# Reordered finish of the last up-projection pair: value convolution, gating, stores and the handoff to the down projection

A Trainium2 kernel in raw Bass, reviewed for correctness before it was run.

## The reference

~~~python
import math
import jax, jax.numpy as jnp
from jax import lax
import numpy as np
D_MODEL = 1024
BATCH = 1
SEQ = 1024
DEPTH = 1
GLA_HEADS = 4
GLA_DK = 128
GLA_DV = 256
GLA_GATE_RANK = 16
GLA_TAU = 16.0
GLA_CHUNK = 64
MLA_HEADS = 8
MLA_Q_RANK = 384
MLA_KV_RANK = 256
MLA_NOPE = 128
MLA_ROPE = 64
MLA_V = 128
ROPE_THETA = 10000.0
ATTN_BLOCK = 128
D_FF = 2816
CONV_WIDTH = 3
DN_ALPHA = (2.0 * DEPTH) ** 0.25
DN_BETA = (8.0 * DEPTH) ** -0.25
LN_EPS = 1e-5
RMS_EPS = 1e-6
IN_SPLITS = (
    GLA_HEADS * GLA_DK,
    GLA_HEADS * GLA_DK,
    GLA_HEADS * GLA_DV,
    GLA_GATE_RANK,
    GLA_HEADS * GLA_DV,
    MLA_Q_RANK,
    MLA_KV_RANK,
    MLA_ROPE,
    D_MODEL,
    D_MODEL,
)
D_IN = sum(IN_SPLITS)
kernel_name = "hybrid_gla_mla_convffn_deepnorm"
def _rmsnorm(x, g):
    xf = x.astype(jnp.float32)
    y = xf * lax.rsqrt(jnp.mean(xf * xf, axis=-1, keepdims=True) + RMS_EPS)
    return (y * g.astype(jnp.float32)).astype(x.dtype)
def _layernorm(x, g, b):
    xf = x.astype(jnp.float32)
    mu = jnp.mean(xf, axis=-1, keepdims=True)
    xc = xf - mu
    var = jnp.mean(xc * xc, axis=-1, keepdims=True)
    y = xc * lax.rsqrt(var + LN_EPS) * g.astype(jnp.float32) + b.astype(jnp.float32)
    return y.astype(x.dtype)
def _rope_tables(positions):
    half = MLA_ROPE // 2
    inv_freq = ROPE_THETA ** (-jnp.arange(half, dtype=jnp.float32) / half)
    ang = positions.astype(jnp.float32)[..., None] * inv_freq
    return jnp.cos(ang), jnp.sin(ang)
def _rope(x, cos, sin):
    half = MLA_ROPE // 2
    xf = x.astype(jnp.float32)
    x1, x2 = xf[..., :half], xf[..., half:]
    out = jnp.concatenate([x1 * cos - x2 * sin, x2 * cos + x1 * sin], axis=-1)
    return out.astype(x.dtype)
def _gla_chunked(q, k, v, log_a):
    B, S, H, DK = q.shape
    DV = v.shape[-1]
    C = GLA_CHUNK
    N = S // C
    def chunk(t):
        return t.astype(jnp.float32).reshape(B, N, C, H, t.shape[-1]).transpose(1, 0, 3, 2, 4)
    qc = chunk(q) * (DK ** -0.5)
    kc = chunk(k)
    vc = chunk(v)
    b = jnp.cumsum(chunk(log_a), axis=3)
    b_last = b[:, :, :, -1:, :]
    q_in = qc * jnp.exp(b)
    k_in = kc * jnp.exp(-b)
    k_st = kc * jnp.exp(b_last - b)
    decay = jnp.exp(b_last[:, :, :, 0, :])
    causal = jnp.tril(jnp.ones((C, C), dtype=bool))
    att = jnp.einsum('nbhid,nbhjd->nbhij', q_in, k_in)
    att = jnp.where(causal, att, 0.0)
    o_intra = jnp.einsum('nbhij,nbhjv->nbhiv', att, vc)
    def step(state, inp):
        q_n, k_n, v_n, d_n = inp
        o_n = jnp.einsum('bhid,bhdv->bhiv', q_n, state)
        state = state * d_n[..., None] + jnp.einsum('bhjd,bhjv->bhdv', k_n, v_n)
        return state, o_n
    s0 = jnp.zeros((B, H, DK, DV), jnp.float32)
    _, o_inter = lax.scan(step, s0, (q_in, k_st, vc, decay))
    o = o_intra + o_inter
    return o.transpose(1, 0, 3, 2, 4).reshape(B, S, H, DV)
def _mla_attention(q_nope, q_rope, k_nope, k_rope, v):
    B, S, H, _ = q_nope.shape
    nblk = S // ATTN_BLOCK
    scale = (MLA_NOPE + MLA_ROPE) ** -0.5
    key_pos = jnp.arange(S)
    def blocks(t):
        return t.reshape((B, nblk, ATTN_BLOCK) + t.shape[2:]).swapaxes(0, 1)
    def attend(args):
        qn, qr, blk = args
        s = (jnp.einsum('bqhd,bkhd->bhqk', qn, k_nope)
             + jnp.einsum('bqhr,bkr->bhqk', qr, k_rope)).astype(jnp.float32) * scale
        q_pos = blk * ATTN_BLOCK + jnp.arange(ATTN_BLOCK)
        mask = key_pos[None, :] <= q_pos[:, None]
        s = jnp.where(mask, s, -jnp.inf)
        p = jax.nn.softmax(s, axis=-1).astype(v.dtype)
        return jnp.einsum('bhqk,bkhv->bqhv', p, v)
    out = lax.map(attend, (blocks(q_nope), blocks(q_rope), jnp.arange(nblk)))
    return out.swapaxes(0, 1).reshape(B, S, H * MLA_V)
def setup_inputs(seed: int = 0) -> dict:
    key = jax.random.key(seed)
    ks = jax.random.split(key, 24)
    f32 = jnp.float32
    L = DEPTH
    def w(k, shape, fan_in, scale=1.0):
        return jax.random.normal(k, shape, f32) * (scale * fan_in ** -0.5)
    def gain(k, shape):
        return 1.0 + 0.02 * jax.random.normal(k, shape, f32)
    def bias(k, shape):
        return 0.02 * jax.random.normal(k, shape, f32)
    x = jax.random.normal(ks[0], (BATCH, SEQ, D_MODEL), f32)
    offs = jax.random.randint(ks[1], (BATCH, 1), 0, 4096, dtype=jnp.int32)
    positions = (offs + jnp.arange(SEQ, dtype=jnp.int32)[None, :]).astype(jnp.int32)
    return {
        "x": x,
        "positions": positions,
        "w_in": w(ks[2], (L, D_MODEL, D_IN), D_MODEL),
        "gla_w_gate_up": w(ks[3], (L, GLA_GATE_RANK, GLA_HEADS * GLA_DK), GLA_GATE_RANK),
        "gla_b_gate": bias(ks[4], (L, GLA_HEADS * GLA_DK)),
        "gla_norm_g": gain(ks[5], (L, GLA_DV)),
        "w_gla_o": w(ks[6], (L, GLA_HEADS * GLA_DV, D_MODEL), GLA_HEADS * GLA_DV),
        "mla_q_norm_g": gain(ks[7], (L, MLA_Q_RANK)),
        "mla_w_uq": w(ks[8], (L, MLA_Q_RANK, MLA_HEADS * (MLA_NOPE + MLA_ROPE)), MLA_Q_RANK),
        "mla_kv_norm_g": gain(ks[9], (L, MLA_KV_RANK)),
        "mla_w_ukv": w(ks[10], (L, MLA_KV_RANK, MLA_HEADS * (MLA_NOPE + MLA_V)), MLA_KV_RANK),
        "w_mla_o": w(ks[11], (L, MLA_HEADS * MLA_V, D_MODEL), MLA_HEADS * MLA_V),
        "w_out": w(ks[12], (L, D_MODEL, D_MODEL), D_MODEL, DN_BETA),
        "ln1_g": gain(ks[13], (L, D_MODEL)),
        "ln1_b": bias(ks[14], (L, D_MODEL)),
        "w_up": w(ks[15], (L, D_MODEL, 2 * D_FF), D_MODEL),
        "conv_w": w(ks[16], (L, CONV_WIDTH, 2 * D_FF), CONV_WIDTH),
        "conv_b": bias(ks[17], (L, 2 * D_FF)),
        "w_down": w(ks[18], (L, D_FF, D_MODEL), D_FF, DN_BETA),
        "ln2_g": gain(ks[19], (L, D_MODEL)),
        "ln2_b": bias(ks[20], (L, D_MODEL)),
    }
def reference(x, positions, w_in, gla_w_gate_up, gla_b_gate, gla_norm_g, w_gla_o,
              mla_q_norm_g, mla_w_uq, mla_kv_norm_g, mla_w_ukv, w_mla_o, w_out,
              ln1_g, ln1_b, w_up, conv_w, conv_b, w_down, ln2_g, ln2_b):
    B, S, D = x.shape
    offsets = []
    acc = 0
    for n in IN_SPLITS[:-1]:
        acc += n
        offsets.append(acc)
    cos, sin = _rope_tables(positions)
    cos_h, sin_h = cos[:, :, None, :], sin[:, :, None, :]
    h = x
    for l in range(DEPTH):
        proj = h @ w_in[l]
        (g_q, g_k, g_v, g_r, g_og, m_cq, m_ckv, m_kr, gate_a, gate_b) = jnp.split(proj, offsets, axis=-1)
        gate_logit = (g_r @ gla_w_gate_up[l] + gla_b_gate[l]).astype(jnp.float32)
        log_a = jax.nn.log_sigmoid(gate_logit) / GLA_TAU
        o = _gla_chunked(g_q.reshape(B, S, GLA_HEADS, GLA_DK),
                         g_k.reshape(B, S, GLA_HEADS, GLA_DK),
                         g_v.reshape(B, S, GLA_HEADS, GLA_DV),
                         log_a.reshape(B, S, GLA_HEADS, GLA_DK)).astype(h.dtype)
        o = _rmsnorm(o, gla_norm_g[l]).reshape(B, S, GLA_HEADS * GLA_DV)
        y_gla = (o * jax.nn.silu(g_og)) @ w_gla_o[l]
        c_q = _rmsnorm(m_cq, mla_q_norm_g[l])
        q = (c_q @ mla_w_uq[l]).reshape(B, S, MLA_HEADS, MLA_NOPE + MLA_ROPE)
        q_nope = q[..., :MLA_NOPE]
        q_rope = _rope(q[..., MLA_NOPE:], cos_h, sin_h)
        c_kv = _rmsnorm(m_ckv, mla_kv_norm_g[l])
        kv = (c_kv @ mla_w_ukv[l]).reshape(B, S, MLA_HEADS, MLA_NOPE + MLA_V)
        k_nope = kv[..., :MLA_NOPE]
        v = kv[..., MLA_NOPE:]
        k_rope = _rope(m_kr, cos, sin)
        y_mla = _mla_attention(q_nope, q_rope, k_nope, k_rope, v) @ w_mla_o[l]
        mixed = (jax.nn.sigmoid(gate_a) * y_gla + jax.nn.sigmoid(gate_b) * y_mla) @ w_out[l]
        h = _layernorm(DN_ALPHA * h + mixed, ln1_g[l], ln1_b[l])
        u = h @ w_up[l]
        u = lax.conv_general_dilated(
            u, conv_w[l][:, None, :].astype(u.dtype), window_strides=(1,),
            padding=[(CONV_WIDTH - 1, 0)],
            dimension_numbers=('NWC', 'WIO', 'NWC'),
            feature_group_count=2 * D_FF) + conv_b[l]
        u_gate, u_val = u[..., :D_FF], u[..., D_FF:]
        f = (jax.nn.silu(u_gate) * u_val) @ w_down[l]
        h = _layernorm(DN_ALPHA * h + f, ln2_g[l], ln2_b[l])
    return h
_drawn_inputs = setup_inputs
def setup_inputs(seed=0):
    import zlib
    import numpy as np
    out = dict(_drawn_inputs(seed))
    spreads = {}
    factors = {'gla_w_gate_up': 3.326,
     'gla_b_gate': 21.68,
     'gla_norm_g': 43.037,
     'mla_q_norm_g': 8.0,
     'mla_kv_norm_g': 8.0,
     'ln1_b': 2.749,
     'conv_b': 6.995,
     'ln2_g': 8.036,
     'ln2_b': 8.359}
    for name, (base, spread) in spreads.items():
        noise = np.random.default_rng([zlib.crc32(name.encode()), seed]).standard_normal(out[name].shape)
        drawn = base * np.exp(spread * noise) if base else spread * noise
        out[name] = __import__('jax').numpy.asarray(drawn.astype(out[name].dtype))
    for name, factor in factors.items():
        out[name] = (out[name] * factor).astype(out[name].dtype)
    return out
~~~

## The kernel before

This version passed the check below.

Parts that the change does not touch are left out, as marked.

~~~python
from contextlib import ExitStack
import concourse.bass as bass
from concourse import mybir
F32 = mybir.dt.float32
F32R = mybir.dt.float32r
I32 = mybir.dt.int32
ALU = mybir.AluOpType
ACT = mybir.ActivationFunctionType
AX = mybir.AxisListType.X
P = 128
HALF = 512
D, S = 1024, 1024
KT, TT = D // P, S // P
GH, DK, DV, RANK, TAU, CHUNK = 4, 128, 256, 16, 16.0, 64
MH, QR, KR, NOPE, ROPE, MV = 8, 384, 256, 128, 64, 128
QKT, KVT = QR // P, KR // P
DFF = 2816
FT = DFF // P
HR = ROPE // 2
THETA = 10000.0
ALPHA = 2.0 ** 0.25
LN_EPS, RMS_EPS = 1e-5, 1e-6
ATT_SCALE = (NOPE + ROPE) ** -0.5
C_Q = 0
C_K = C_Q + GH * DK
C_V = C_K + GH * DK
C_R = C_V + GH * DV
C_OG = C_R + RANK
C_CQ = C_OG + GH * DV
C_KR = C_CQ + QR + KR
C_GA = C_KR + ROPE
C_GB = C_GA + D
CW = QR + KR + ROPE
LAT = [(0, 240), (240, 240), (480, CW - 480)]
CHUNKS = S // CHUNK
PI = 3.141592653589793
# ... lines 37 to 45 left out
def block_kernel(nc, x, positions, w_in, gla_w_gate_up, gla_b_gate, gla_norm_g, w_gla_o, mla_q_norm_g,
# ... lines 47 to 49 left out
    with ctx:
        def sem(name):
            return ctx.enter_context(nc.semaphore(name))
        def dram(name, shape):
            return nc.dram_tensor(name, shape, F32, kind="Internal").ap()
        psum_all = ctx.enter_context(nc.psum_tensor("psum_all", [P, 8 * HALF], F32))
# ... lines 56 to 67 left out
        KB = 1024
        base = 16512
        RSZ = 92 * KB
# ... lines 71 to 131 left out
        OT_AT = [0, 1, 6, 7, 4, 5, 2, 3]
        OT_ORDER = [0, 1, 4, 5, 2, 3, 6, 7]
# ... lines 134 to 194 left out
        QK = KT // 2
# ... lines 196 to 274 left out
        WOUT = [(th, dh, part) for th in range(2) for dh in range(2) for part in ((1, 0) if th and dh else (0, 1))]
# ... lines 276 to 292 left out
        PAIRS = FT // 2
        PRODUCTS = 14 * PAIRS
        OPERANDS = ("A11", "A12", "S1", "S4", "S2", "S3", "A22")
# ... lines 296 to 304 left out
        def moving(k):
            return ((b11_hi, b11_lo), (b21_hi, b21_lo), (t1_hi, t1_lo), (b22_hi, b22_lo),
                    (t2_hi, t2_lo), (t3_hi, t3_lo), (t4_hi, t4_lo))[k]
        def up_bank(u, c):
            return psum[4 * u + c]
        w_landed = [sem("w_landed0"), sem("w_landed1")]
# ... lines 311 to 379 left out
        PARAMS = 11
# ... lines 381 to 406 left out
        STEPS = MH * TT
        FILL = {0: 0, 1: 1, 4: 2, 5: 3}
        def fill(h, qb):
            return h + 1 < MH and qb in FILL
        EARLY = {57: 0, 58: 1, 59: 2, 60: 3, 61: 4, 62: 6, 64: 5}
        early = list(EARLY.values())
        LASTG = {"r": 1, "og": 3, "v": 3, "qk": 3, "gb": 3, "ga": 3, "glao": 3}
# ... lines 414 to 435 left out
        FOUR = range(4)
        T_DVE = [(what, k) for k in range(KT) for what in ("affine", "h_lo")]
# ... lines 438 to 441 left out
        T_ACT = [("r11", k) for k in FOUR] + [("h_hi", k) for k in FOUR]
# ... lines 443 to 451 left out
        T_ORDER = (0, 4, 1, 5, 6, 7, 2, 3)
# ... lines 453 to 459 left out
        def _(sp):
            def vv_load(h):
                if h >= 2:
                    sp.wait_ge(sm["pv_mm"], 2 * (h - 1))
                for p in range(2):
                    sp.dma_start(vv[h % 2][p][:, :, :].bitcast(F32), d_v[p].rearrange("(t p) (h c) -> h p t c", p=P, h=MH)[h]).then_inc(vv_in[h % 2], 16)
            for t in range(TT):
                sp.dma_start(x_tok[t][:, :], x[0, t * P:(t + 1) * P, :]).then_inc(tile_in[t], 16)
            def slot_load(n):
                name, k, c, parts = slots[n]
                if name[0] == "mla":
                    at = 0
                    for what, src in parts:
                        kk = QKT if what == "q" else KVT
                        dst = w_raw[n % 2][:, at * P:(at + kk) * P].rearrange("p (k c) -> p k c", k=kk)
                        sp.dma_start(dst, src).then_inc(w_landed[wbuf(n)], 16)
                        at += kk
                else:
                    for c0, cc, src in parts:
                        sp.dma_start(raw(n, k, c)[:, :, c0:c0 + cc], src).then_inc(w_landed[wbuf(n)], 16)
            for n in range(down0):
                if n >= 2:
                    sp.wait_ge(w_split, n - 1)
                slot_load(n)
                if slots[n][0] == ("mla", 1):
                    for g in range(2 * TT):
                        t, q2 = divmod(g, 2)
                        sp.wait_ge(*ev_at[gid[("va", t, q2)]])
                        for p in range(2):
                            sp.dma_start(d_v[p][t * P:(t + 1) * P, q2 * HALF:(q2 + 1) * HALF], v_st[g % 3][p][:, :].bitcast(F32)).then_inc(v_out[g % 3], 16)
                    for i in range(3):
                        sp.wait_ge(v_out[i], 32 * len(range(i, 2 * TT, 3)))
                    vv_load(0)
                    vv_load(1)
                if n - 2 in heads_v:
                    vv_load(heads_v[n - 2])
            def up_load(m, u, value):
                i = 2 * m + u
                at = w_raw[u][:, value * 2 * HALF:(value + 1) * 2 * HALF].rearrange("p (k c) -> p k c", k=KT)
                c0 = value * DFF + i * P
                sp.dma_start(at, wup[:, :, c0:c0 + P]).then_inc((upv_in if value else upg_in)[u], 16)
            def f_store(m, u, half):
                sp.wait_ge(sm["f_ok"], 4 * m + 2 * u + half + 1)
                sp.dma_start(d_f[2 * m + u, :, half * HALF:(half + 1) * HALF], up_g[u][half][:, :]).then_inc(f_out[u], 16)
            def f_load(q):
                sp.dma_start(f_raw[q % 8][:, :], d_f[q % FT]).then_inc(tile_in[q % 8], 16)
            for u in range(2):
                sp.wait_ge(w_split, down0 - 1 if wbuf(down0 - 2) == u else down0)
                up_load(0, u, 0)
                up_load(0, u, 1)
            for t in range(TT):
                sp.wait_ge(sm["ln_n"], t + 1)
                sp.dma_start(d_h[t * P:(t + 1) * P, :], h_tok[:, t, :]).then_inc(sm["h_stored"], 16)
            for m in range(PAIRS):
                if m + 1 < PAIRS:
                    for u in range(2):
                        sp.wait_ge(sm["s_ok"], 8 * m + (5, 8)[u])
                        up_load(m + 1, u, 0)
                if m >= 1:
                    for u in range(2):
                        for half in range(2):
                            f_store(m - 1, u, half)
                if m + 1 < PAIRS:
                    for u in range(2):
                        sp.wait_ge(sm["up_w"], 14 * m + 13 + u)
                        up_load(m + 1, u, 1)
            sp.wait_ge(sm["up_w"], PRODUCTS)
            slot_load(down0)
            slot_load(down0 + 1)
            sp.wait_ge(sm["up_mm"], PRODUCTS - 10)
            for u in range(2):
                sp.wait_ge(f_out[u], 32 * (PAIRS - 1))
            for q in range(8):
                f_load(q)
            for u in range(2):
                for half in range(2):
                    f_store(PAIRS - 1, u, half)
            for i in range(FT):
                if i >= 2:
                    sp.wait_ge(w_split, down0 + i - 1)
                    slot_load(down0 + i)
                for q in (2 * i + 8, 2 * i + 9):
                    if q >= 2 * FT:
                        continue
                    if q == FT - 2:
                        for u in range(2):
                            sp.wait_ge(f_out[u], 32 * PAIRS)
                    sp.wait_ge(sm["fs_lo"], q - 7)
                    f_load(q)
            sp.wait_ge(sm["ln2_end"], 2)
            sp.dma_start(out[0, (TT - 1) * P:, HALF:D], z_tok[:, TT - 1, HALF:D]).then_inc(sm["out_stored"], 16)
        @block.gpsimd
        def _(pool):
            ms = Chain(pool, consts)
            ms.done(nc.gpsimd.memset(zero_col[:, :], 0.0))
            ms.done(nc.gpsimd.memset(ident[:, :], 1.0))
            ms.done(nc.gpsimd.memset(mask_gla[:, :], 1.0))
            ms.wait()
            ms.done(nc.gpsimd.affine_select(ident[:, :], ident[:, :], pattern=[[-1, P]], compare_op=ALU.is_equal,
                                            fill=0.0, base=0, channel_multiplier=1))
            ms.done(nc.gpsimd.affine_select(mask_gla[:, :], mask_gla[:, :], pattern=[[1, P]], compare_op=ALU.is_ge,
                                            fill=0.0, base=0, channel_multiplier=-1))
            ms.wait()
            ms.done(nc.gpsimd.memset(mask_gla[0:CHUNK, CHUNK:P], 0.0))
            ms.done(nc.gpsimd.memset(ones64[:, :], 1.0))
# ... lines 565 to 567 left out
            def split_part(n, part, parts):
# ... lines 569 to 572 left out
                if part == 0:
                    pool.wait_ge(w_landed[b], landed_value[n])
                    if n >= down0 and n < down0 + 2:
                        pool.wait_ge(sm["up_mm"], PRODUCTS - 4 if n == down0 else PRODUCTS)
                    elif n >= 2:
                        pool.wait_ge(*used_at(n - 2))
                wc.done(nc.gpsimd.tensor_copy(w_hi[b][:, w], w_raw[b][:, w]))
                wc.wait()
                low = nc.gpsimd.tensor_tensor(w_lo[b][:, w], w_raw[b][:, w], w_hi[b][:, w].bitcast(F32), ALU.subtract)
                if part == parts - 1:
# ... lines 583 to 598 left out
            ms.done(nc.gpsimd.memset(mask_att[:, S - P:S], 0.0))
            ms.wait()
            nc.gpsimd.affine_select(mask_att[:, S - P:S], mask_att[:, S - P:S], pattern=[[-1, P]], compare_op=ALU.is_ge,
                                    fill=1e30, base=0, channel_multiplier=1).then_inc(sm["mask_ok"], 1)
# ... lines 603 to 616 left out
            def up_low(g):
                pool.wait_ge(sm["up_hi"], g + 1)
                nc.gpsimd.tensor_tensor(ring(g, True), operand(g), ring(g).bitcast(F32), ALU.subtract).then_inc(sm["up_w"], 1)
            def w_sum(dst, a, b, op):
                nc.gpsimd.tensor_tensor(dst[:, :], a, b, op).then_inc(sm["s_ok"], 1)
            for m in range(PAIRS):
                g0 = 14 * m
# ... lines 624 to 641 left out
            for t in range(TT - 1):
                pool.wait_ge(sm["ln2_g"], t + 1)
                nc.gpsimd.tensor_tensor(z_tok[:, t, :], z_tok[:, t, :], ln2_bt[:, :], ALU.add).then_inc(sm["ln2_ok"], 1)
        @block.tensor
        def _(pe):
# ... lines 647 to 1022 left out
            for i in range(2):
                for t in (1, 2, 3, 5, 6, 7):
                    if i == 0 and t in (1, 5):
                        pe.wait_ge(sm["f_ok"], 4 * PAIRS - (2 if t == 1 else 0))
                    down(i, t)
            for i in range(2, FT - 2):
# ... lines 1029 to 1036 left out
        def _(ve):
            vc = Chain(ve, vs)
            def op(ins):
                vc.done(ins)
                vc.wait()
            def split_lo(lo, src, hi, s_=None):
                return nc.vector.tensor_tensor(lo, src, hi.bitcast(F32), ALU.subtract)
            V = nc.vector
# ... lines 1045 to 1052 left out
            ve.wait_ge(sm["par_mm"], 1)
            V.tensor_copy(cw[:, :, :], psum[7][:, 0:8 * FT].rearrange("p (a b) -> p a b", a=4)).then_inc(sm["par_ok"], 1)
            V.tensor_scalar(lat_g[:, 0:QKT], lat_g[:, 0:QKT], -ATT_SCALE, None, ALU.mult).then_inc(sm["par_ok"], 1)
            n_sig = [0]
# ... lines 1057 to 1062 left out
            def gate_sums(h):
                ve.wait_ge(sm["gate_l"], h + 1)
                op(V.scalar_tensor_tensor(gb_n[:, :], gb_b[:, :], 0.0, gb_e[:, :], ALU.min, ALU.subtract))
                for c in range(CHUNKS):
                    cc = slice(c * CHUNK, (c + 1) * CHUNK)
                    vc.done(V.tensor_tensor_scan(gb_b[:, cc], ones64[:, :], gb_n[:, cc], 0.0, ALU.mult, ALU.add))
                vc.wait()
                b3 = gb_b[:, :].rearrange("p (c i) -> p c i", i=CHUNK)
                n3 = gb_n[:, :].rearrange("p (c i) -> p c i", i=CHUNK)
                op(V.tensor_copy(b_last[:, :], b3[:, :, CHUNK - 1]))
                V.tensor_tensor(n3, b_last[:, :].unsqueeze(2).broadcast_to((P, CHUNKS, CHUNK)), b3, ALU.subtract).then_inc(sm["gate_scan"], 1)
            def prep(h):
# ... lines 1075 to 1077 left out
                vc.done(V.tensor_tensor(k_in[:, :], k_raw[:, :], gb_b[:, :], ALU.mult))
                vc.wait()
                op(V.tensor_tensor(k_raw[:, :], k_raw[:, :], gb_n[:, :], ALU.mult))
                q4v = q_raw[:, :].rearrange("p (t c i) -> p t c i", c=2, i=CHUNK)
# ... lines 1082 to 1099 left out
            def state_up(h, t):
# ... lines 1101 to 1104 left out
                else:
                    ve.wait_ge(sm["st_ev"], i)
                    V.scalar_tensor_tensor(state[:, :], state[:, :], dec2[:, t:t + 1], psum[6][:, 0:DV], ALU.mult, ALU.add).then_inc(sm["st_ev"], 1)
            gate_sums(0)
            prep(0)
            for j in range(4):
                og_group(0, j)
            for h in range(GH):
# ... lines 1113 to 1117 left out
                ve.wait_ge(sm["o_ev"], TT * (h + 1))
                V.tensor_scalar(rs, ss, 1.0 / DV, RMS_EPS, ALU.mult, ALU.add).then_inc(sm["norm_v"], 1)
                ve.wait_ge(sm["norm_s"], h + 1)
                op(V.reciprocal(rs, rs))
# ... lines 1122 to 1153 left out
            MAGIC = 12582912.0
# ... lines 1155 to 1177 left out
            vc.done(V.tensor_scalar(rq, rq, 1.0 / QR, RMS_EPS, ALU.mult, ALU.add))
            V.tensor_scalar(rk, rk, 1.0 / KR, RMS_EPS, ALU.mult, ALU.add).then_inc(sm["lat_v"], 1)
            ve.wait_ge(sm["lat_s"], 1)
            op(V.reciprocal(small[:, 16:32], small[:, 16:32]))
            vc.done(V.tensor_tensor(c_tok[:, :, 0:QR], c_tok[:, :, 0:QR], rq.unsqueeze(2).broadcast_to((P, TT, QR)), ALU.mult))
            V.tensor_tensor(c_tok[:, :, QR:QR + KR], c_tok[:, :, QR:QR + KR], rk.unsqueeze(2).broadcast_to((P, TT, KR)), ALU.mult).then_inc(sm["lat_ok"], 1)
            def rotate(x1, x2, cs, sn, r1, r2, t1, t2, last_read):
                vc.done(V.tensor_tensor(t1, x1, cs, ALU.mult))
                vc.done(V.tensor_tensor(t2, x2, sn, ALU.mult))
                vc.wait()
                op(V.tensor_tensor(r1, t1, t2, ALU.subtract))
                vc.done(V.tensor_tensor(t1, x2, cs, ALU.mult))
# ... lines 1190 to 1194 left out
            def chain_read(ins):
                vc.done(ins)
                vc.wait()
            rotate(c_tok[:, :, kr0:kr0 + HR], c_tok[:, :, kr0 + HR:kr0 + ROPE], cos[:, :, :], sin[:, :, :],
                   kst3[:, :, 0:HR], kst3[:, :, HR:ROPE], rtmp[:, :, :], rtmp2[:, :, :], chain_read)
# ... lines 1200 to 1209 left out
            def pj_low(h, j):
                u = 4 * (h - 1) + j
                ve.wait_ge(sm["pj_hi"], u + 1)
                dst, hs = (qT, kT)[j // 2][h % 2], slice(j % 2 * HALF, (j % 2 + 1) * HALF)
                split_lo(dst[1][:, hs], psum[7], dst[0][:, hs]).then_inc(sm["pj_lo"], 1)
            h3 = (P, MH, HR)
            for t in range(TT + 2):
                if t < TT:
# ... lines 1218 to 1221 left out
                    R_ = qr_rot[t % 2]
# ... lines 1223 to 1234 left out
                else:
                    for j in (2 * (t - TT), 2 * (t - TT) + 1):
                        ve.wait_ge(sm["p0_hi"], j + 1)
                        dst, hs = (qT, kT)[j // 2][0], slice(j % 2 * HALF, (j % 2 + 1) * HALF)
                        split_lo(dst[1][:, hs], bank(("p0", j)), dst[0][:, hs]).then_inc(ev_v, 1)
            ve.wait_ge(sm["mask_ok"], 1)
            for s in range(STEPS + 2):
# ... lines 1242 to 1276 left out
            for g in range(17):
                if g < 16:
# ... lines 1279 to 1283 left out
                    ve.wait_ge(sm["mo_ev"], g + 1)
                    V.tensor_tensor(mx[g % 2][:, :], mx[g % 2][:, :], mm_st[g % 2][:, :], ALU.add).then_inc(sm["mix_ok"], 1)
                if g >= 1:
                    f, hs = (g - 1) // 2, slice((g - 1) % 2 * HALF, ((g - 1) % 2 + 1) * HALF)
# ... lines 1288 to 1291 left out
            def row_var(stats, mvt, rst, t, sem_v):
                vc.wait()
                op(V.bn_aggr(mvt[:, t, :], stats[:, t, :]))
                V.tensor_scalar(rst[:, t, 0:1], mvt[:, t, 1:2], LN_EPS, None, ALU.add).then_inc(sem_v, 1)
            def row_scale(mvt, rst, t, sem_s, sem_r):
                ve.wait_ge(sem_s, t + 1)
                op(V.reciprocal(rst[:, t, 1:2], rst[:, t, 0:1]))
                V.scalar_tensor_tensor(rst[:, t, 2:3], mvt[:, t, 0:1], -1.0, rst[:, t, 1:2], ALU.mult, ALU.mult).then_inc(sem_r, 1)
            def rows_low(k):
# ... lines 1301 to 1303 left out
                else:
                    ve.wait_ge(sm["hT_mm"], k + 1)
                V.tensor_scalar(bk, bk, ln_cols[:, 0, k:k + 1], ln_cols[:, 1, k:k + 1], ALU.mult, ALU.add).then_inc(sm["t_dve"], 1)
                ve.wait_ge(*act_made("h_hi", k))
                lo, hi = (b11_lo, b11_hi) if k < QK else (b21_lo, b21_hi)
                split_lo(lo[:, k % QK, :], bk, hi[:, k % QK, :]).then_inc(sm["t_dve"], 1)
            def out_rows(th, dh):
                for t in range(4 * th, 4 * th + 4):
# ... lines 1312 to 1314 left out
                    ve.wait_ge(sm["wo_mm"], n + 1)
                    V.scalar_tensor_tensor(h_tok[:, t, c], h_tok[:, t, c], ALPHA, psum[4 * (1 - dh) + t % 4], ALU.mult, ALU.add).then_inc(sm["wo_ev"], 1)
                    ve.wait_ge(sm["wo_ev"], n + 1)
                    row_stats(h_tok, bst, t, dh)
# ... lines 1319 to 1348 left out
            def t2_part(j):
                ve.wait_ge(*dve_made("t3_lo", j))
                V.scalar_tensor_tensor(psum[T2_BANK[j]], psum[T2_BANK[j]], ln_cols[:, 1, j:j + 1], r11[:, j, :],
                                       ALU.add, ALU.add).then_inc(sm["t_dve"], 1)
            def t2_low(j):
                ve.wait_ge(*act_made("t2_hi", j))
# ... lines 1355 to 1378 left out
            for j in range(QK):
                t4_low(j)
            def taps(dst, out_ap, b0, half, fcol):
                c0 = b0 * HALF + half * HALF
                lo = 1 if half == 0 else 0
                op(V.scalar_tensor_tensor(dst[:, lo:HALF], psum_all[:, c0 + lo - 1:c0 + HALF - 1], cw[:, 1, fcol:fcol + 1],
                                          dst[:, lo:HALF], ALU.mult, ALU.add))
                lo = 2 if half == 0 else 0
                if half == 0 and out_ap is not dst:
                    vc.done(V.tensor_copy(out_ap[:, 0:lo], dst[:, 0:lo]))
                return V.scalar_tensor_tensor(out_ap[:, lo:HALF], psum_all[:, c0 + lo - 2:c0 + HALF - 2], cw[:, 0, fcol:fcol + 1],
                                              dst[:, lo:HALF], ALU.mult, ALU.add)
            def gate_conv(m, u, half):
                ve.wait_ge(sm["g_id"], 4 * m + 2 * half + u + 1)
                dst = up_g[u][half][:, :]
                taps(dst, dst, 4 * u, half, 2 * m + u).then_inc(sm["g_c"], 1)
            def value_conv(m, u, half):
                i = 4 * m + 2 * u + half
                ve.wait_ge(sm["v_id"], i + 1)
                scratch = up_bank(u, 1)
                if i:
                    ve.wait_ge(sm["f_ok"], i)
                taps(up_v[half][:, :], scratch, 4 * u + 2, half, FT + 2 * m + u).then_inc(sm["v_c"], 1)
                ve.wait_ge(sm["v_c"], i + 1)
                vc.wait()
                ve.wait_ge(sm["g_si"], 4 * m + 2 * half + u + 1)
                V.tensor_tensor(up_g[u][half][:, :], up_g[u][half][:, :], scratch, ALU.mult).then_inc(sm["f_ok"], 1)
            def add_u2(m, u):
                ve.wait_ge(sm["up_mm"], 14 * m + 9 + u)
                ve.wait_ge(sm["snap"], 4 * m + u + 3)
                V.tensor_tensor(u2_sb[u][:, :], up_bank(u, 3), p1_sb[u][:, :], ALU.add).then_inc(sm["u_sum"], 1)
                ve.wait_ge(sm["u_sum"], 6 * m + 2 * u + 1)
                V.tensor_tensor(up_bank(u, 1), up_bank(u, 1), u2_sb[u][:, :], ALU.add).then_inc(sm["u_sum"], 1)
            def add_u3(m, u):
                ve.wait_ge(sm["up_mm"], 14 * m + 11 + u)
                op(V.tensor_tensor(up_bank(u, 2), up_bank(u, 2), u2_sb[u][:, :], ALU.add))
                V.tensor_tensor(up_bank(u, 3), up_bank(u, 2), p5_sb[u][:, :], ALU.add).then_inc(sm["u_sum"], 1)
            def f_low(i):
                for k in range(2):
                    ve.wait_ge(sm["fs_hi"], 2 * i + k + 1)
                    split_lo(f_part(i, k)[1][:, :], f_raw[(2 * i + k) % 8][:, :], f_part(i, k)[0][:, :]).then_inc(sm["fs_lo"], 1)
            for m in range(PAIRS):
                gate_conv(m, 0, 0)
                gate_conv(m, 1, 0)
                add_u2(m, 0)
                gate_conv(m, 0, 1)
                add_u2(m, 1)
                add_u3(m, 0)
                gate_conv(m, 1, 1)
                add_u3(m, 1)
                if m == PAIRS - 1:
                    f_low(0)
                for u in range(2):
                    for half in range(2):
                        value_conv(m, u, half)
            for i in range(FT):
                dh, kk = divmod(i, FT // 2)
                if i:
                    f_low(i)
                if 2 <= i < 2 + TT:
                    t = i - 2
                    ve.wait_ge(ln_in, 32)
                    ve.wait_ge(row_in[t], 32)
                    op(V.tensor_tensor(z_tok[:, t, :], z_tok[:, t, :], ln1_gt[:, :], ALU.mult))
                    vc.done(V.tensor_tensor(z_tok[:, t, :], z_tok[:, t, :], ln1_bt[:, :], ALU.add))
                if i == FT // 2:
                    vc.wait()
                    for t in range(TT):
                        ve.wait_ge(sm["dn_mm"], t + 1)
                        V.scalar_tensor_tensor(z_tok[:, t, 0:HALF], z_tok[:, t, 0:HALF], ALPHA, psum[t], ALU.mult, ALU.add).then_inc(sm["dn_ev"], 1)
                    ve.wait_ge(sm["dn_ev"], TT)
                    for t in range(TT):
                        row_stats(z_tok, bst2, t, 0)
            ve.wait_ge(ln_in, 64)
            for t in range(TT + 2):
                if t < TT:
                    ve.wait_ge(sm["dn_mm"], TT + t + 1)
                    V.scalar_tensor_tensor(z_tok[:, t, HALF:D], z_tok[:, t, HALF:D], ALPHA, psum[t], ALU.mult, ALU.add).then_inc(sm["dn_ev"], 1)
                    ve.wait_ge(sm["dn_ev"], TT + t + 1)
                    row_stats(z_tok, bst2, t, 1)
# ... lines 1459 to 1468 left out
            for g in range(2):
                c = slice(g * HALF, (g + 1) * HALF)
                vc.wait(vc.n - 1 + g)
                V.tensor_tensor(z_tok[:, TT - 1, c], z_tok[:, TT - 1, c], ln2_bt[:, c], ALU.add).then_inc(sm["ln2_end"], 1)
        @block.scalar
        def _(ac):
            A = nc.scalar
            sc = Chain(ac, as_)
            def op(ins):
                sc.done(ins)
                sc.wait()
            for k in range(3):
                ac.dma_start(cw_rows[:, k, :], conv_w[0, k].rearrange("(j p) -> j p", p=P)).then_inc(par_landed, 16)
# ... lines 1482 to 1505 left out
            def og_group(h, j):
# ... lines 1507 to 1509 left out
                sig_users.append(ev_at[gid[("og", h, j)]])
            def gate_group(kind, dst):
                name, c, j = kind
                u = stage()
# ... lines 1514 to 1517 left out
                stored[u % 2] += 16
                ac.dma_start(dst[f * P:(f + 1) * P, j % 2 * HALF:(j % 2 + 1) * HALF], sig[u % 2][:, :]).then_inc(sig_st[u % 2], 16)
                sig_users.append((sig_st[u % 2], stored[u % 2]))
            def v_group(h, j):
                A.copy(v_tok[h % 2][:, 2 * j:2 * j + 2, :], got(("v", h, j)).rearrange("p (a b) -> p a b", a=2)).then_inc(ev_a, 1)
            def gates(h):
# ... lines 1524 to 1526 left out
                for half in range(2):
                    hs = slice(half * HALF, (half + 1) * HALF)
                    sc.done(A.activation(gb_b[:, hs], psum[4 + half], ACT.Identity, bias=b_gate[:, h:h + 1]))
                    sc.done(A.activation(gb_e[:, hs], psum[4 + half], ACT.Abs, bias=b_gate[:, h:h + 1]))
                sc.wait()
                op(A.activation(gb_e[:, :], gb_e[:, :], ACT.Exp, scale=-1.0))
                A.activation(gb_e[:, :], gb_e[:, :], ACT.Ln, bias=1.0).then_inc(sm["gate_l"], 1)
                ac.wait_ge(sm["gate_scan"], h + 1)
                sc.done(A.activation(gb_e[:, :], gb_b[:, :], ACT.Exp, scale=1.0 / TAU))
                sc.done(A.activation(gb_n[:, :], gb_n[:, :], ACT.Exp, scale=1.0 / TAU))
                sc.done(A.activation(dec[:, :], b_last[:, :], ACT.Exp, scale=1.0 / TAU))
                A.activation(gb_b[:, :], gb_b[:, :], ACT.Exp, scale=-1.0 / TAU).then_inc(sm["gate_exp"], 1)
            def op_load(k):
                ac.dma_start(oT_raw[:, OT_AT[k], :], d_og[k * P:(k + 1) * P, :]).then_inc(op_in[k], 16)
            def qk_groups(h):
                for j in range(4):
                    dst, hs = (q_raw, k_raw)[j // 2], slice(j % 2 * HALF, (j % 2 + 1) * HALF)
                    A.copy(dst[:, hs], got(("qk", h, j))).then_inc(ev_a, 1)
            for half in range(2):
                A.copy(rT[:, half * HALF:(half + 1) * HALF], got(("r", half))[0:RANK, :]).then_inc(ev_a, 1)
# ... lines 1547 to 1552 left out
            for h in range(GH):
# ... lines 1554 to 1559 left out
                for t in range(TT):
# ... lines 1561 to 1572 left out
                    sc.done(A.copy(o_tok[:, t, :], psum[5][:, 0:DV]))
                    sc.wait()
                    A.activation(sq_junk[:, :], o_tok[:, t, :], ACT.Square, accum_out=small[:, t:t + 1]).then_inc(sm["o_ev"], 1)
                if last_head:
# ... lines 1577 to 1648 left out
            for c in range(QKT + KVT):
                for half in range(2):
                    A.activation(cT_hi[:, c, half * HALF:(half + 1) * HALF], got(("cT", c, half)), ACT.Copy, scale=lat_g[:, c:c + 1]).then_inc(sm["hi_ok"], 1)
            for m in range(2):
                for half in range(2):
# ... lines 1654 to 1712 left out
            for s in range(STEPS + 3):
# ... lines 1714 to 1725 left out
                if s < STEPS:
# ... lines 1727 to 1732 left out
                    A.activation(p_sb[s % 3][:, 0:w], psum_all[:, (s % 2) * S:(s % 2) * S + w], ACT.Exp, bias=nbias[:, s % 2:s % 2 + 1],
                                 scale=-1.0, accum_out=psums[:, s % 2:s % 2 + 1]).then_inc(sm["p_exp"], 1)
                if fill(h, qb):
                    pj_high(h + 1, FILL[qb])
# ... lines 1737 to 1765 left out
            def row_norms(rows, rst, t, names, first=0, last=TT):
# ... lines 1767 to 1770 left out
                if t > first:
                    ac.wait_ge(r_, t)
                    A.activation(rows[:, t - 1, :], rows[:, t - 1, :], ACT.Identity, bias=rst[:, t - 1, 2:3], scale=rst[:, t - 1, 1:2]).then_inc(n_, 1)
            def up_high(g):
                m, k, u = g // 14, g % 14 // 2, g % 2
# ... lines 1776 to 1779 left out
                else:
                    ac.wait_ge(sm["up_mm"], g - 7)
                if k in (0, 1):
                    ac.wait_ge(upg_in[u], 16 * (m + 1))
# ... lines 1784 to 1792 left out
            for k in range(QK):
                bk = psum[4 + k]
                ac.wait_ge(sm["hT_mm"], k + 1)
                A.activation(r11[:, k, :], bk, ACT.Copy, scale=ln_cols[:, 0, k:k + 1]).then_inc(sm["t_act"], 1)
            for k in range(QK):
                ac.wait_ge(*dve_made("affine", k))
# ... lines 1799 to 1804 left out
                A.copy(r21[:, k, :], bk).then_inc(sm["t_act"], 1)
                A.copy(b21_hi[:, k, :], bk).then_inc(sm["t_act"], 1)
            def snap1(m, u):
                if m:
                    ac.wait_ge(sm["u_sum"], 6 * m - 5 + 2 * u)
                ac.wait_ge(sm["up_mm"], 14 * m + u + 1)
                A.copy(p1_sb[u][:, :], up_bank(u, 0)).then_inc(sm["snap"], 1)
            def snap5(m, u):
                if m:
                    ac.wait_ge(sm["u_sum"], 6 * m - 1 + u)
                ac.wait_ge(sm["up_mm"], 14 * m + 5 + u)
                A.copy(p5_sb[u][:, :], up_bank(u, 1)).then_inc(sm["snap"], 1)
            def gate_id(m, u, half):
                if half:
                    ac.wait_ge(sm["u_sum"], 6 * m + 2 * u + 2)
                else:
                    ac.wait_ge(sm["up_mm"], 14 * m + 3 + u)
                if m:
                    ac.wait_ge(f_out[u], 32 * m)
                fc = 2 * m + u
                A.activation(up_g[u][half][:, :], up_bank(u, half), ACT.Identity, bias=cw[:, 3, fc:fc + 1], scale=cw[:, 2, fc:fc + 1]).then_inc(sm["g_id"], 1)
            def gate_silu(m, u, half):
                ac.wait_ge(sm["g_c"], 4 * m + 2 * half + u + 1)
                A.activation(up_g[u][half][:, :], up_g[u][half][:, :], ACT.Silu).then_inc(sm["g_si"], 1)
            def value_id(m, u, half):
                i = 4 * m + 2 * u + half
                ac.wait_ge(sm["up_mm"], 14 * m + 13 + u)
                if i >= 2:
                    ac.wait_ge(sm["v_c"], i - 1)
                fc = FT + 2 * m + u
                A.activation(up_v[half][:, :], up_bank(u, 2 + half), ACT.Identity, bias=cw[:, 3, fc:fc + 1], scale=cw[:, 2, fc:fc + 1]).then_inc(sm["v_id"], 1)
            def r12_part(j):
                ac.wait_ge(sm["hT_mm"], KT + 1 + T_ORDER.index(j))
                A.activation(r12[:, j, :], psum[T1_BANK[j]], ACT.Identity, bias=ln_cols[:, 1, j:j + 1],
                             scale=ln_cols[:, 0, j:j + 1]).then_inc(sm["t_act"], 1)
            def b22_part(j):
                k = QK + j
                bk = psum[T2_BANK[j]]
                ac.wait_ge(sm["hT_mm"], KT + 1 + T_ORDER.index(k))
                op(A.activation(bk, bk, ACT.Identity, bias=ln_cols[:, 1, k:k + 1], scale=ln_cols[:, 0, k:k + 1]))
                A.copy(b22_hi[:, j, :], bk).then_inc(sm["t_act"], 1)
            def t1_high(j):
                ac.wait_ge(*dve_made("t1", j))
                A.copy(t1_hi[:, j, :], psum[T1_BANK[j]]).then_inc(sm["t_act"], 1)
            def t3_high(j):
                ac.wait_ge(*dve_made("t3", j))
                A.copy(t3_hi[:, j, :], psum[T2_BANK[j]]).then_inc(sm["t_act"], 1)
            def t2_high(j):
                ac.wait_ge(*dve_made("t2", j))
# ... lines 1854 to 1897 left out
            for m in range(PAIRS):
                for k in range(14):
                    g = 14 * m + k
                    if g >= 5 and g + 7 < PRODUCTS:
                        up_high(g + 7)
                    if k == 0 and m:
                        value_id(m - 1, 1, 0)
                        value_id(m - 1, 1, 1)
                    if k in (1, 2) and m:
                        snap1(m, k - 1)
                    if k == (3 if m else 6):
                        gate_id(m, 0, 0)
                    if k == (4 if m else 7):
                        gate_id(m, 1, 0)
                        gate_silu(m, 0, 0)
                    if k in (5, 6) and m:
                        snap5(m, k - 5)
                    if k == (5 if m else 8):
                        gate_silu(m, 1, 0)
                    if k == 9:
                        gate_id(m, 0, 1)
                    if k == 10:
                        gate_id(m, 1, 1)
                    if k == 11:
                        gate_silu(m, 0, 1)
                    if k == 12:
                        gate_silu(m, 1, 1)
                    if k == 12 and m == PAIRS - 1:
                        ac.wait_ge(sm["up_mm"], PRODUCTS - 6)
                        f_high(0)
                    if k == 13:
                        value_id(m, 0, 0)
                        value_id(m, 0, 1)
            value_id(PAIRS - 1, 1, 0)
            value_id(PAIRS - 1, 1, 1)
            ac.wait_ge(sm["up_mm"], PRODUCTS)
            for i in range(FT):
                if i >= 2 and i < FT - 1:
                    ac.wait_ge(*used_at(slot_no[("down", i - 2)]))
                    ac.wait_ge(sm["fs_lo"], 2 * i - 2)
                if i:
                    f_high(i)
                if i == 0:
                    ac.dma_start(ln1_gt[:, :], ln1_g[0].partition_broadcast(P)).then_inc(ln_in, 16)
                    ac.dma_start(ln1_bt[:, :], ln1_b[0].partition_broadcast(P)).then_inc(ln_in, 16)
                    for t in range(TT):
                        ac.dma_start(z_tok[:, t, :], d_h[t * P:(t + 1) * P, :]).then_inc(row_in[t], 16)
                if i == FT // 2 + 1:
                    for u in range(2):
                        ac.wait_ge(f_out[u], 32 * PAIRS)
                    ac.dma_start(ln2_gt[:, :], ln2_g[0].partition_broadcast(P)).then_inc(ln_in, 16)
                    ac.dma_start(ln2_bt[:, :], ln2_b[0].partition_broadcast(P)).then_inc(ln_in, 16)
            for t in range(TT):
                row_norms(z_tok, lrs2, t, ("ln2_v", "ln2_s", "ln2_r", "ln2_n"))
                if t >= 4:
                    ac.wait_ge(sm["ln2_ok"], t - 3)
                    ac.dma_start(out[0, (t - 4) * P:(t - 3) * P, :], z_tok[:, t - 4, :]).then_inc(sm["out_stored"], 16)
            ac.wait_ge(sm["ln2_r"], TT)
            for g in range(2):
                c = slice(g * HALF, (g + 1) * HALF)
                A.activation(z_tok[:, TT - 1, c], z_tok[:, TT - 1, c], ACT.Identity, bias=lrs2[:, TT - 1, 2:3],
                             scale=lrs2[:, TT - 1, 1:2]).then_inc(sm["ln2_n"], 1)
            for t in range(TT - 4, TT - 1):
                ac.wait_ge(sm["ln2_ok"], t + 1)
# ... lines 1962 to 1965 left out
_INS = ["x", "positions", "w_in", "gla_w_gate_up", "gla_b_gate", "gla_norm_g", "w_gla_o", "mla_q_norm_g", "mla_w_uq",
        "mla_kv_norm_g", "mla_w_ukv", "w_mla_o", "w_out", "ln1_g", "ln1_b", "w_up", "conv_w", "conv_b", "w_down",
        "ln2_g", "ln2_b"]
def kernel(**inputs):
# ... lines 1970 to 1975 left out
    for name in _INS:
        a = _np.ascontiguousarray(inputs[name])
        arrays[f"in_{name}_dram"] = a
        args.append(nc.dram_tensor(f"in_{name}_dram", a.shape, _mybir.dt.from_np(a.dtype), kind="ExternalInput").ap())
    out = nc.dram_tensor("out_0_dram", (1, S, D), F32, kind="ExternalOutput").ap()
# ... lines 1981 to 1984 left out
~~~

## The change

In the last pair, the second-half value block in `up_bank(u, 3)` is complete before the final Strassen product lands. The change convolves and gates that half early, except for its first two tokens, which need the last two columns of the first half. Once product `14 * m + 13 + u` is in, only a short seam and the first half remain. ScalarE, VectorE and SP adopt the half-1-first order, `u2_sb` serves as the extra staging buffer, and `f_high(0)` moves one step earlier.

~~~diff
--- before.py
+++ after.py
@@ -498,9 +498,9 @@
                 at = w_raw[u][:, value * 2 * HALF:(value + 1) * 2 * HALF].rearrange("p (k c) -> p k c", k=KT)
                 c0 = value * DFF + i * P
                 sp.dma_start(at, wup[:, :, c0:c0 + P]).then_inc((upv_in if value else upg_in)[u], 16)
             def f_store(m, u, half):
-                sp.wait_ge(sm["f_ok"], 4 * m + 2 * u + half + 1)
+                sp.wait_ge(sm["f_ok"], 4 * m + 2 * u + (half if m < PAIRS - 1 else 1 - half) + 1)
                 sp.dma_start(d_f[2 * m + u, :, half * HALF:(half + 1) * HALF], up_g[u][half][:, :]).then_inc(f_out[u], 16)
             def f_load(q):
                 sp.dma_start(f_raw[q % 8][:, :], d_f[q % FT]).then_inc(tile_in[q % 8], 16)
             for u in range(2):
@@ -531,9 +531,9 @@
                 sp.wait_ge(f_out[u], 32 * (PAIRS - 1))
             for q in range(8):
                 f_load(q)
             for u in range(2):
-                for half in range(2):
+                for half in (1, 0):
                     f_store(PAIRS - 1, u, half)
             for i in range(FT):
                 if i >= 2:
                     sp.wait_ge(w_split, down0 + i - 1)
@@ -1402,8 +1402,31 @@
                 ve.wait_ge(sm["v_c"], i + 1)
                 vc.wait()
                 ve.wait_ge(sm["g_si"], 4 * m + 2 * half + u + 1)
                 V.tensor_tensor(up_g[u][half][:, :], up_g[u][half][:, :], scratch, ALU.mult).then_inc(sm["f_ok"], 1)
+            def end_conv_main(u):
+                m = PAIRS - 1
+                ve.wait_ge(sm["v_id"], 4 * m + u + 1)
+                b, dst, sums, fcol = up_bank(u, 3), up_v[u], up_bank(u, 1), FT + 2 * m + u
+                op(V.scalar_tensor_tensor(dst[:, 1:HALF], b[:, 0:HALF - 1], cw[:, 1, fcol:fcol + 1], dst[:, 1:HALF], ALU.mult, ALU.add))
+                op(V.scalar_tensor_tensor(sums[:, 2:HALF], b[:, 0:HALF - 2], cw[:, 0, fcol:fcol + 1], dst[:, 2:HALF], ALU.mult, ALU.add))
+                ve.wait_ge(sm["g_si"], 4 * m + 2 + u + 1)
+                op(V.tensor_tensor(up_g[u][1][:, 2:HALF], up_g[u][1][:, 2:HALF], sums[:, 2:HALF], ALU.mult))
+            def end_conv_seam(u):
+                m = PAIRS - 1
+                ve.wait_ge(sm["up_mm"], 14 * m + 13 + u)
+                b, dst, sums, fcol = up_bank(u, 2), up_v[u], up_bank(u, 1), FT + 2 * m + u
+                op(V.scalar_tensor_tensor(dst[:, 0:1], b[:, HALF - 1:HALF], cw[:, 1, fcol:fcol + 1], dst[:, 0:1], ALU.mult, ALU.add))
+                op(V.scalar_tensor_tensor(sums[:, 0:2], b[:, HALF - 2:HALF], cw[:, 0, fcol:fcol + 1], dst[:, 0:2], ALU.mult, ALU.add))
+                V.tensor_tensor(up_g[u][1][:, 0:2], up_g[u][1][:, 0:2], sums[:, 0:2], ALU.mult).then_inc(sm["f_ok"], 1)
+            def end_conv_first(u):
+                m = PAIRS - 1
+                ve.wait_ge(sm["v_id"], 4 * m + 2 + u + 1)
+                ve.wait_ge(sm["f_ok"], 4 * m + 2 * u + 1)
+                ve.wait_ge(sm["g_si"], 4 * m + u + 1)
+                vc.done(taps(u2_sb[u][:, :], up_bank(u, 1), 4 * u + 2, 0, FT + 2 * m + u))
+                vc.wait()
+                V.tensor_tensor(up_g[u][0][:, :], up_g[u][0][:, :], up_bank(u, 1), ALU.mult).then_inc(sm["f_ok"], 1)
             def add_u2(m, u):
                 ve.wait_ge(sm["up_mm"], 14 * m + 9 + u)
                 ve.wait_ge(sm["snap"], 4 * m + u + 3)
                 V.tensor_tensor(u2_sb[u][:, :], up_bank(u, 3), p1_sb[u][:, :], ALU.add).then_inc(sm["u_sum"], 1)
@@ -1425,13 +1448,18 @@
                 add_u2(m, 1)
                 add_u3(m, 0)
                 gate_conv(m, 1, 1)
                 add_u3(m, 1)
-                if m == PAIRS - 1:
-                    f_low(0)
-                for u in range(2):
-                    for half in range(2):
-                        value_conv(m, u, half)
+                if m < PAIRS - 1:
+                    for u in range(2):
+                        for half in range(2):
+                            value_conv(m, u, half)
+            f_low(0)
+            end_conv_main(0)
+            end_conv_main(1)
+            for u in range(2):
+                end_conv_seam(u)
+                end_conv_first(u)
             for i in range(FT):
                 dh, kk = divmod(i, FT // 2)
                 if i:
                     f_low(i)
@@ -1825,8 +1853,18 @@
                 A.activation(up_g[u][half][:, :], up_bank(u, half), ACT.Identity, bias=cw[:, 3, fc:fc + 1], scale=cw[:, 2, fc:fc + 1]).then_inc(sm["g_id"], 1)
             def gate_silu(m, u, half):
                 ac.wait_ge(sm["g_c"], 4 * m + 2 * half + u + 1)
                 A.activation(up_g[u][half][:, :], up_g[u][half][:, :], ACT.Silu).then_inc(sm["g_si"], 1)
+            def end_value_id(u, half):
+                m = PAIRS - 1
+                fc = FT + 2 * m + u
+                if half:
+                    ac.wait_ge(sm["u_sum"], 6 * m + u + 5)
+                    ac.wait_ge(sm["v_c"], 4 * m - 1 + u)
+                else:
+                    ac.wait_ge(sm["up_mm"], 14 * m + 13 + u)
+                A.activation((up_v if half else u2_sb)[u][:, :], up_bank(u, 2 + half), ACT.Identity, bias=cw[:, 3, fc:fc + 1],
+                             scale=cw[:, 2, fc:fc + 1]).then_inc(sm["v_id"], 1)
             def value_id(m, u, half):
                 i = 4 * m + 2 * u + half
                 ac.wait_ge(sm["up_mm"], 14 * m + 13 + u)
                 if i >= 2:
@@ -1921,16 +1959,17 @@
                     if k == 11:
                         gate_silu(m, 0, 1)
                     if k == 12:
                         gate_silu(m, 1, 1)
-                    if k == 12 and m == PAIRS - 1:
+                    if k == 11 and m == PAIRS - 1:
                         ac.wait_ge(sm["up_mm"], PRODUCTS - 6)
                         f_high(0)
-                    if k == 13:
+                    if k == 13 and m < PAIRS - 1:
                         value_id(m, 0, 0)
                         value_id(m, 0, 1)
-            value_id(PAIRS - 1, 1, 0)
-            value_id(PAIRS - 1, 1, 1)
+            for half in (1, 0):
+                for u in range(2):
+                    end_value_id(u, half)
             ac.wait_ge(sm["up_mm"], PRODUCTS)
             for i in range(FT):
                 if i >= 2 and i < FT - 1:
                     ac.wait_ge(*used_at(slot_no[("down", i - 2)]))
~~~

## The check

The check is the build for the chip, then a run in the instruction-level simulator with its race detector on. The run must end, and the outputs must be finite and agree with the reference within bounds. The ways it can end:

A. it passes
B. a data race: two accesses to the same memory (SBUF, PSUM or DRAM) that nothing orders, a PSUM bank conflict among them
C. a semaphore race: a wait that different increments can meet, or an increment or clear that is not ordered with a wait and can change what the wait sees
D. deadlock or hang: instructions wait on each other for ever, whether the build finds the cycle, the simulator stops, or the run times out
E. NaN or inf turns up in an output or on the way
F. wrong values: finite, but they differ from the reference by more than the check allows
G. a read of memory that was never written or still holds another tile's data, or an access out of bounds
H. the build refuses the kernel: no space, an operand or instruction that the hardware rules do not allow, or a check of the builder such as low-precision accumulation
I. the chip stops the program with an error

## The review, before the run

Here PAIRS = 11, so the last pair is m = 10 and PRODUCTS = 154.

**Semaphore counts**
- `v_id`: the `for half in (1, 0)` loop over `end_value_id` gives 41 and 42 for half 1, then 43 and 44 for half 0. `end_conv_main` waits for `4 * m + u + 1` (41, 42) and `end_conv_first` for `4 * m + 2 + u + 1` (43, 44). These match.
- `f_ok`: the order is seam(0) 41, first(0) 42, seam(1) 43, first(1) 44. `f_store` now waits `2 * u + (1 - half) + 1` past 40, which matches. PE waits for 42 before banks 1–3 and 44 before banks 5–7. Both still mean that this u is finished.
- `v_c` stops at 40. `end_value_id` waits for 39 and 40, the last reads of `up_v[0]` and `up_v[1]` in pair 9. No visible wait needs more.
- `u_sum`: `6 * m + u + 5` is the `add_u3(m, u)` increment, so bank 3 is final.
- `g_si`: half 1 is `4 * m + 2 + u + 1` and half 0 is `4 * m + u + 1`, in ScalarE's order.

**Deadlock**
- `f_high(0)` now precedes `gate_silu(m, 1, 1)`. Its loads need `up_w` 154, `up_mm` 144 and pair 9's stores.
- The last `up_high` is issued at k = 6, and no product needs that SiLU. `gate_conv(m, 1, 1)` precedes `f_low(0)` and needs only `gate_id` at k = 10. No cycle was found.

**Values**
- Token 512 takes w1·b2[511] and w0·b2[510]. Token 513 takes w0·b2[511], and its w1 term came from `end_conv_main`.
- Columns 2 onward are gated in main and columns 0:2 in the seam, so each is multiplied once.
- In `end_conv_first`, `taps` copies columns 0:2 and fills the rest. Each instruction has at most one PSUM tensor input, and outputs are fp32.

**Buffers**
- `up_bank(u, 1)` as scratch: the gate reads finished earlier. The seam's read of columns 0:2 is ordered before the overwrite by `ve.wait_ge(sm["f_ok"], 4 * m + 2 * u + 1)`.
- `u2_sb[u]`: ScalarE's write follows its own `u_sum` wait, so the `add_u2` and `add_u3` reads are done.
- `u2_sb` now lives past `up_mm` 154. The `ln1_gt`, `ln1_bt` and `z_tok` loads wait only for 154, so any overlay on `u2_sb` would be a race. The layout is not shown. A rough size count does not force an overlay.
- `up_g[u][1]`: main's product is chained before the seam, whose `f_ok` releases the store.

**PSUM banks, the least trusted place**
- `end_conv_seam(u)` waits only with `ve.wait_ge(sm["up_mm"], 14 * m + 13 + u)`, then VectorE reads `up_bank(u, 2)` columns 510 and 511.
- `end_value_id(u, 0)` waits for exactly the same value, `ac.wait_ge(sm["up_mm"], 14 * m + 13 + u)`, and ScalarE reads all 512 columns of that same bank.
- Before seam(0), VectorE has observed `v_id` only up to 42, while the bank 2 read raises it to 43. Before seam(1) it has seen 43, while the bank 6 read raises it to 44. Nothing orders either pair, in either direction.
- The old `value_conv` waited for `v_id` before touching the bank. Every visible case where both engines read one bank is likewise ordered, as with `pj_hi` before `pj_low`.
- The Trainium skill's PSUM page says two engines on one bank and quadrant collide even when both only read; both accesses here span all 128 partitions. `end_conv_first` has the right wait, but it comes after the seam.
- In likely timing VectorE arrives late, after `f_low(0)` and both mains, so the reads may not overlap in a given run. A detector that goes by ordering would still report the pair. One that ignores read against read would let it through, and the values would be right.

**Other bank checks**
- Main reads bank 3 or 7 and writes bank 1 or 5 while PE writes bank 2 or 6. These are disjoint.
- `end_value_id(1, 1)` on bank 7 against main(0) on banks 3 and 1 is also disjoint.

Chances: A 0.37, B 0.52, C 0.01, D 0.03, E 0.01, F 0.03, G 0.01, H 0.01, I 0.01.

Forecast: B

## The result

The version failed with a data race.

~~~text
PsumBankConflict: PSUM bank conflict (core 0): DVE READ(psum_all) and the earlier Activation READ(psum_all) both use PSUM bank 2, partitions 0-31, and nothing orders them: the earlier instruction is Activation instruction #1136 and engine DVE is only synchronized with Activation instructions through #1135. Two engines may not access one 2048-byte PSUM bank within the same 32-partition quadrant at the same time, reads included and whether or not their bytes overlap (here partitions 0-127 on Activation and 0-127 on DVE): the bank is one single-ported RAM per partition and the hardware does not arbitrate. On trn2 the NEFF runs to completion and NRT reports TRAINIUM_NC_ERROR_TYPE_PSUM_COLLISION (NRT_EXEC_COMPLETED_WITH_ERR, code 1004), a colliding read can return corrupted data and a colliding Activation or DVE write is mostly dropped; measured for every pairing of a PE write, an Activation read or write and a DVE read or write in one block, clean across quadrants and across banks. Order the two with a semaphore wait, or put them on different banks. (neuron-cc's scheduler fences such pairs, in a pass concourse does not run; Tile serializes the accesses to each PSUM bank.)
Prior Instruction I-18127 : ACT Activation wait:S[up_mm]>=153 out=[dt.float32@u2_sb0_227_set:[[512, 128], [1, 512]]] in=[dt.float32@psum_all_set+1024:[[4096, 128], [1, 512]], dt.float32@cw_209_set+174:[[176, 128], [1, 1]], dt.float32@cw_209_set+130:[[176, 128], [1, 1]], 0] func=ActivationFunctionType.Identity  update:S[v_id]++1
Current Instruction I-15124 : DVE TensorScalarPtr wait:S[up_mm]>=153 out=[dt.float32@up_v0_221_set:[[512, 128], [1, 1]]] in=[dt.float32@psum_all_set+1535:[[4096, 128], [1, 1]], dt.float32@cw_209_set+86:[[176, 128], [1, 1]], dt.float32@up_v0_221_set:[[512, 128], [1, 1]]] op0=AluOpType.mult reverse0=False op1=AluOpType.add reverse1=False apply_transpose=False is_tensor_scalar_addr=False is_scalar_tensor_tensor=True is_tensor_tensor_scan=False negate_second_output=False  update:S[vs]++1
~~~

## The repair

A later version passed the same check. Against the failing version:

~~~diff
--- before.py
+++ after.py
@@ -1407,26 +1407,25 @@
                 m = PAIRS - 1
                 ve.wait_ge(sm["v_id"], 4 * m + u + 1)
                 b, dst, sums, fcol = up_bank(u, 3), up_v[u], up_bank(u, 1), FT + 2 * m + u
                 op(V.scalar_tensor_tensor(dst[:, 1:HALF], b[:, 0:HALF - 1], cw[:, 1, fcol:fcol + 1], dst[:, 1:HALF], ALU.mult, ALU.add))
                 op(V.scalar_tensor_tensor(sums[:, 2:HALF], b[:, 0:HALF - 2], cw[:, 0, fcol:fcol + 1], dst[:, 2:HALF], ALU.mult, ALU.add))
                 ve.wait_ge(sm["g_si"], 4 * m + 2 + u + 1)
                 op(V.tensor_tensor(up_g[u][1][:, 2:HALF], up_g[u][1][:, 2:HALF], sums[:, 2:HALF], ALU.mult))
             def end_conv_seam(u):
                 m = PAIRS - 1
-                ve.wait_ge(sm["up_mm"], 14 * m + 13 + u)
+                ve.wait_ge(sm["v_id"], 4 * m + 2 + u + 1)
                 b, dst, sums, fcol = up_bank(u, 2), up_v[u], up_bank(u, 1), FT + 2 * m + u
                 op(V.scalar_tensor_tensor(dst[:, 0:1], b[:, HALF - 1:HALF], cw[:, 1, fcol:fcol + 1], dst[:, 0:1], ALU.mult, ALU.add))
                 op(V.scalar_tensor_tensor(sums[:, 0:2], b[:, HALF - 2:HALF], cw[:, 0, fcol:fcol + 1], dst[:, 0:2], ALU.mult, ALU.add))
                 V.tensor_tensor(up_g[u][1][:, 0:2], up_g[u][1][:, 0:2], sums[:, 0:2], ALU.mult).then_inc(sm["f_ok"], 1)
             def end_conv_first(u):
                 m = PAIRS - 1
-                ve.wait_ge(sm["v_id"], 4 * m + 2 + u + 1)
                 ve.wait_ge(sm["f_ok"], 4 * m + 2 * u + 1)
                 ve.wait_ge(sm["g_si"], 4 * m + u + 1)
                 vc.done(taps(u2_sb[u][:, :], up_bank(u, 1), 4 * u + 2, 0, FT + 2 * m + u))
                 vc.wait()
                 V.tensor_tensor(up_g[u][0][:, :], up_g[u][0][:, :], up_bank(u, 1), ALU.mult).then_inc(sm["f_ok"], 1)
             def add_u2(m, u):
                 ve.wait_ge(sm["up_mm"], 14 * m + 9 + u)
                 ve.wait_ge(sm["snap"], 4 * m + u + 3)
                 V.tensor_tensor(u2_sb[u][:, :], up_bank(u, 3), p1_sb[u][:, :], ALU.add).then_inc(sm["u_sum"], 1)
~~~

## Which parts matter

Each of these was run through the same check:

- only the part of the repair at lines 1416 to 1416 (from `ve.wait_ge(sm["up_mm"], 14 * m + 13 + u)`) of the failing version: passed the check
- only the part of the repair at lines 1423 to 1423 (from `ve.wait_ge(sm["v_id"], 4 * m + 2 + u + 1)`) of the failing version: failed with a data race, as before

## Why

**The fault.** In the last pair m = PAIRS − 1 = 10. Two engines read PSUM bank 2 after the same event, and neither waits for the other.

- ScalarE runs `end_value_id(0, 0)`. Its wait is `ac.wait_ge(sm["up_mm"], 14 * m + 13 + u)`, which is 153, and it reads all 512 columns of `up_bank(0, 2)` into `u2_sb[0]`.
- VectorE runs `end_conv_seam(0)`. Its wait is `ve.wait_ge(sm["up_mm"], 14 * m + 13 + u)`, also 153, and it reads `b[:, HALF - 1:HALF]` from the same bank.

**Matching the message.** The prior instruction waits for `S[up_mm]>=153`, writes `u2_sb0` and reads `psum_all` from element 1024. With HALF = 512, 1024 is the start of bank 2. The current instruction also waits for 153, writes one column of `up_v0` and reads element 1535, which is 1024 + 511. These are the two accesses above.

**Why nothing orders them.** The loop `for half in (1, 0)` over `end_value_id` raises `v_id` to 41 and 42 for half 1, then to 43 for `(0, 0)` and 44 for `(1, 0)`. In this pair, before the first seam, VectorE has waited on `v_id` only in `end_conv_main`, for `4 * m + u + 1`, which is 41 and 42. So it is known to be past `end_value_id(1, 1)` but not past the next activation, `end_value_id(0, 0)`. This agrees with the message, which gives activation #1136 as the conflict and #1135 as the last synchronized.

The `up_mm` wait orders each reader after TensorE's write. It does not order the readers against each other. The seam needs no value from the activation of half 0, so no data dependence supplies the missing order. The first wait that would is `ve.wait_ge(sm["v_id"], 4 * m + 2 + u + 1)`, and it stands in `end_conv_first`, after the seam.

By the same count the trip u = 1 has the gap on bank 6. `end_conv_first(0)` has seen 43, while the bank 6 read raises `v_id` to 44. The run stopped on bank 2, so no message shows this second pair.

**The repair.** The changed line in `end_conv_seam` waits for `v_id` 43 (u = 0) or 44 (u = 1). VectorE then reads the bank only after ScalarE has finished with it. TensorE's write stays ordered too, because the activation that raises `v_id` to that value itself waited for `up_mm` 153 or 154. Applied alone, this line passed the check. It is a cure, since it adds the order that was missing.

Deleting the `v_id` wait from `end_conv_first` has nothing to do with the fault. Applied alone, it failed with a data race as before. With the new seam wait in place, the deleted one is redundant: `end_conv_first(u)` follows `end_conv_seam(u)` on the same engine and waited for the same value.

**Not settled.** The message reports missing order. It does not say whether the two reads overlapped in time in that run. The time the new wait costs is not shown. The message also names putting the two accesses on different banks; that was not run.

## On a chip

It can, if the two reads overlap in time: the Trainium skill's PSUM page measures overlapping streams of ScalarE and VectorE reads of one bank and quadrant as a `PSUM_COLLISION` with status 1004, and says that colliding readers mostly get wrong data, less of it for smaller footprints. Nothing shown says how often they would overlap here; VectorE first runs `f_low(0)` and both `end_conv_main` calls and may arrive late.

## The review in hindsight

The review named the fault and its lines. The deciding step was to compare what VectorE had observed with what the other reader would raise: "Before seam(0), VectorE has observed `v_id` only up to 42, while the bank 2 read raises it to 43." The message says the same in instruction numbers. It also saw that the right wait existed but came after the seam, and moving it to the head of the seam, in place of the `up_mm` wait, is exactly the repair.

One weakness is the 0.37 left for A, explained by "One that ignores read against read would let it through". The rule that it had just cited counts reads against reads, and the check lists a PSUM bank conflict under B, so once "Nothing orders either pair, in either direction" was established, less ground remained for that much weight, though the check does not say how its detector treats two reads.

Its other open suspicion, an overlay of `u2_sb` with the later loads, was rightly kept below this one. The repaired version leaves those loads as they were and passed.

## What to carry to other kernels

When a change lets a second engine read a PSUM bank earlier, look for a wait between the two readers as well as between the writer and each reader: two engines that wait for the same producer value are not ordered against each other by those waits. Check this by bank and 32-partition quadrant, even for a one-column read with no data dependence on the other engine. Write down the semaphore value that the reading engine has already observed and the value that the other engine's access will raise; if the first is lower and no other wait orders the two accesses, in either direction, a wait is missing or stands too late.
